# A change to a kernel

A Trainium2 kernel in Tile. Each change is traced through the code before it is run; then its result is given, and at the end why.

## The inputs

From the reference program:

~~~python
D_MODEL = 1024
BATCH = 1
SEQ = 512
DEPTH = 1
M_HEADS = 4
M_V_DIM = 128
M_QK_DIM = 64
M_CHUNK = 64
A_HEADS = 8
A_HEAD_DIM = 64
WINDOWS = (128, 512, 2048)
DILATIONS = (1, 4, 16)
ROT_DIM = A_HEAD_DIM // 4
ROPE_THETA = 500000.0
MIX_WIDTH = M_HEADS * M_V_DIM + A_HEADS * A_HEAD_DIM
IN_SPLITS = (M_HEADS * M_QK_DIM, M_HEADS * M_QK_DIM, M_HEADS * M_V_DIM, M_HEADS * M_V_DIM,
             4 * M_HEADS, A_HEADS * A_HEAD_DIM, A_HEADS * A_HEAD_DIM, A_HEADS * A_HEAD_DIM)
IN_COLS = sum(IN_SPLITS)
D_FF = 2816
N_MOD = 9
HALF_STEP = 0.5
EPS = 1e-6
NEG_INF = -1e30
DEPTH_2 = 2
RMS_EPS = 1e-6
LN_EPS = 1e-5
MIX_WIDTH_2 = D_MODEL
POOL_WIDTH = MIX_WIDTH_2 // 2
POOL_WINDOWS = (2, 4, 8, 16)
POOL_GROUPS = len(POOL_WINDOWS)
POOL_GROUP_DIM = POOL_WIDTH // POOL_GROUPS
SSM_WIDTH = MIX_WIDTH_2 - POOL_WIDTH
SSM_GROUP_DIM = 16
SSM_GROUPS = SSM_WIDTH // SSM_GROUP_DIM
SSM_STATE = 64
DT_MIN = 0.001
DT_MAX = 0.1
CONV_CHANNELS = D_MODEL
CONV_KERNEL = 31
def setup_inputs(seed=0):
    out = dict(first_inputs(seed))
    for name, value in second_inputs(seed + 1).items():
        if name != "x":
            out[name + "_2"] = value
    return out
def setup_inputs(seed=0):
    import zlib
    import numpy as np
    out = dict(_drawn_inputs(seed))
    spreads = {}
    factors = {'g_ffn1': 8.0,
     'g_mix': 7.428,
     'g_q': 8.0,
     'g_k': 8.0,
     'g_mh': 64.0,
     'g_ffn2': 8.0,
     'pool_scale_2': 3.244,
     'ssm_log_dt_2': 19.77,
     'ssm_a_re_2': 64.0,
     'ssm_a_im_2': 19.319,
     'ssm_b_re_2': 30.32,
     'ssm_b_im_2': 29.632,
     'ssm_c_re_2': 30.032,
     'ssm_c_im_2': 30.176,
     'conv_b_2': 4.371,
     'conv_ln_g_2': 2.742,
     'conv_ln_b_2': 8.0}
    for name, (base, spread) in spreads.items():
        noise = np.random.default_rng([zlib.crc32(name.encode()), seed]).standard_normal(out[name].shape)
        drawn = base * np.exp(spread * noise) if base else spread * noise
        out[name] = __import__('jax').numpy.asarray(drawn.astype(out[name].dtype))
    for name, factor in factors.items():
        out[name] = (out[name] * factor).astype(out[name].dtype)
    return out
~~~

## The kernel

This version passes the check below. Parts that the changes do not touch are left out, as marked.

~~~python
import math
from contextlib import ExitStack, contextmanager
import numpy as np
import concourse.bass as bass
import concourse.tile as tile
from concourse import mybir
F32 = mybir.dt.float32
F32R = mybir.dt.float32r
BF16 = mybir.dt.bfloat16
I32 = mybir.dt.int32
AF = mybir.ActivationFunctionType
ALU = mybir.AluOpType
AX = mybir.AxisListType
PSUM = bass.MemoryType.PSUM
P = 128
S = 512
D = 1024
NB = D // P
FF = 2816
NF = FF // P
EPS = 1e-6
NEG = -1e30
HALF = {None: slice(0, S), 0: slice(0, S // 2), 1: slice(S // 2, S)}
TB = {None: range(4), 0: range(2), 1: range(2, 4)}
BUFS = {"t": 10, "h": 16}
GF = 26
WR, WS = 4, 6
WA = 4
FIRST = 3
FIRST_PRIO = 300
H_LATER = 100
TAIL1, TAIL2, TAIL3 = 2, 3, 3
class Ctx:
    def __init__(self, tc, stack):
        self.tc = tc
        self.nc = tc.nc
        pool = lambda name, **kw: stack.enter_context(tc.tile_pool(name=name, **kw))
# ... lines 38 to 41 left out
        self.raws = pool("raws", bufs=4, side="right")
        self.blk = pool("blk", bufs=1, side="right")
        self.sm = pool("sm", bufs=16, side="right")
        self.acc = pool("acc", bufs=4, space=PSUM)
# ... lines 46 to 49 left out
    def name(self, s):
        self.n += 1
        return f"{s}{self.n}"
    def b(self, dt=F32, tag="t"):
        return (self.act if tag == "h" else self.blk).tile([P, S], dt, tag=tag, name=self.name(tag), bufs=BUFS[tag])
    @contextmanager
    def region(self, name, side="right", ring=False):
        with ExitStack() as st:
            open_ = lambda n, sd: st.enter_context(self.tc.tile_pool(name=n, bufs=1, side=sd))
            if ring:
                self.rings.append(open_(name + "g", "left"))
            p = open_(name, side)
            self.regions.append(p)
            yield p
            self.regions.pop()
            if ring:
                self.rings.pop()
    @property
    def X(self):
        return self.regions[-1]
    def xb(self, tag, bufs, dt=F32, pool=None):
        if tag == "g":
            pool = self.rings[-1]
        return (pool or self.X).tile([P, S], dt, tag=tag, name=self.name(tag), bufs=bufs)
    def xc(self, shape, name, dt=F32, pool=None):
        return (pool or self.X).tile(shape, dt, tag=name, name=name, bufs=1)
    def small(self, n, dt=F32):
        assert n <= 64
        t = self.sm.tile([P, 64], dt, tag="s", name=self.name("s"))
        return t[:, :n]
    def c(self, shape, name, dt=F32):
        return self.const.tile(shape, dt, tag=name, name=name)
    def pacc(self):
        return self.acc.tile([P, 512], F32, tag="acc", name=self.name("pa"))
    def paux(self):
        return self.aux.tile([P, 512], F32, tag="aux", name=self.name("px"))
    @contextmanager
    def later(self, n):
        with self.tc.high_priority(offset=-n):
            yield
def split(g, hi, lo, src, eng=None):
    g.nc.scalar.activation(hi, src, AF.Copy)
    (eng or g.nc.vector).tensor_tensor(lo, src, hi.bitcast(F32), ALU.subtract)
def load_w(g, src, kk, cols):
    nc = g.nc
    raw = g.raws.tile([P, S], F32, tag="wr", name=g.name("wr"), bufs=WR)
    hi = g.w.tile([P, S], F32R, tag="wh", name=g.name("wh"), bufs=WS)
    lo = g.w.tile([P, S], F32R, tag="wl", name=g.name("wl"), bufs=WS)
    n = kk * cols
    v = lambda t: t[:, :n].rearrange("p (k n) -> p k n", k=kk)
    nc.sync.dma_start(v(raw), src)
    split(g, hi[:, :n], lo[:, :n], raw[:, :n])
    return v(hi), v(lo)
def mm3(g, out, lh, ll, rh, rl, start, stop):
    nc = g.nc
    nc.tensor.matmul(out, lhsT=lh, rhs=rh, start=start, stop=False)
    nc.tensor.matmul(out, lhsT=lh, rhs=rl, start=False, stop=False)
    nc.tensor.matmul(out, lhsT=ll, rhs=rh, start=False, stop=stop)
def kview(w, r0, kk, c0, cols):
    return w[r0:r0 + kk * P, c0:c0 + cols].rearrange("(k p) n -> p k n", p=P)
def load_cols(g, w, kk, c0, cols, r0=0):
    out = []
    step = S // cols
    for k in range(0, kk, step):
        n = min(step, kk - k)
        hi, lo = load_w(g, kview(w, r0 + k * P, n, c0, cols), n, cols)
        out += [(hi[:, j, :], lo[:, j, :]) for j in range(n)]
    return out
def gemm(g, out, wk, act, m=None):
    n = len(wk)
    for k in range(n):
        wh, wl = wk[k]
        ah, al = act[k]
        mm3(g, out, wh, wl, ah, al, k == 0, k == n - 1)
def timed(ap):
    return ap.rearrange("p (c j) -> p j c", j=4)
def phased(ap):
    return ap.rearrange("p (j c) -> p j c", j=4)
def flip_blocks(g, src):
    p = g.paux()
    for i in range(4):
        s = slice(i * P, (i + 1) * P)
        g.nc.tensor.transpose(p[:, s], src[i], g.ident[:])
    return p
class Feed:
    def __init__(self, g, w, cols, act, ahead=2):
        self.g, self.w, self.cols, self.act = g, w, list(cols), act
        self.ready = []
        self.ahead = ahead
    def load(self):
        while self.cols and len(self.ready) < self.ahead:
            self.ready.append(load_cols(self.g, self.w, len(self.act), self.cols.pop(0), P))
    def next(self):
        self.load()
        wk = self.ready.pop(0)
        p = self.g.pacc()
        gemm(self.g, p[:], wk, self.act)
        self.load()
        return p
def fm_gemm(g, w, c0, act, bank=None):
    wk = load_cols(g, w, len(act), c0, P)
    p = bank() if bank else g.pacc()
    gemm(g, p[:], wk, act)
    return p
def fm_group(g, w, cols, act, n=NB):
    ps = [g.pacc() if i < 4 else g.paux() for i in range(len(cols))]
    for k0 in range(0, n, 4):
        wks = [load_cols(g, w, min(4, n - k0), c0, P, r0=k0 * P) for c0 in cols]
        steps = [(k, i) for k in range(k0, min(k0 + 4, n)) for i in range(len(cols))]
        for k, i in steps:
            mm3(g, ps[i][:], *wks[i][k - k0], *act[k], k == 0, k == n - 1)
    return ps
def halves_out(g, w, blocks, rows, r0, acts, evac):
    wks = [load_cols(g, w, rows, m * P, P, r0=r0) for m in blocks]
    ps = [g.pacc() for _ in blocks]
    for h in range(2):
        for m, p, wk in zip(blocks, ps, wks):
            s = HALF[h]
            gemm(g, p[:, s], wk, [(hi[:, s], lo[:, s]) for hi, lo in acts])
            evac(m, p, h)
def halves_in(g, wks, nrm, bank):
    ps = [bank() for _ in wks]
    for h in range(2):
        act = nrm.acts(h)
        steps = [(k, i) for k in range(NB) for i in range(len(wks))]
        if h:
            steps.sort(key=lambda s: s[1])
        for k, i in steps:
            mm3(g, ps[i][:, HALF[h]], *wks[i][k], *act[k], k == 0, k == NB - 1)
    return ps
def rsqrt_small(g, out, v, n, V=None):
    nc = g.nc
    V = V or nc.vector
    s = g.small(n)
    nc.scalar.activation(s, v, AF.Sqrt)
    r = g.small(n)
    nc.vector.reciprocal(r, s)
    q = g.small(n)
    nc.vector.scalar_tensor_tensor(q, r, -0.5, r, op0=ALU.mult, op1=ALU.mult)
    V.tensor_tensor(q, q, v, ALU.mult)
    nc.vector.scalar_tensor_tensor(out, q, 1.5, r, op0=ALU.add, op1=ALU.mult)
class SumSq:
    def __init__(self, g):
        self.g = g
        self.t = None
    def add(self, t, scale=1.0, h=None):
        g, nc = self.g, self.g.nc
        s = HALF[h]
        q = g.b()
        nc.scalar.activation(q[:, s], t[:, s], AF.Square, scale=scale)
        if self.t is None:
            self.t = q
        else:
            nc.vector.tensor_tensor(self.t[:, s], self.t[:, s], q[:, s], ALU.add)
    def phases(self):
        g = self.g
        p = g.paux()
        for j in range(4):
            g.nc.tensor.matmul(p[:, j:j + 1], lhsT=self.t[:, j::4], rhs=g.ones[:, :1], start=True, stop=True)
        return p[:, :4]
    def cols(self, h=None):
        g, nc = self.g, self.g.nc
        p = g.paux()
        blocks = TB[h]
        for j, i in enumerate(blocks):
            nc.tensor.matmul(p[:, j:j + 1], lhsT=self.t[:, i * P:(i + 1) * P], rhs=g.ones[:, :1], start=True, stop=True)
        return p[:, :len(blocks)]
def bcast_cols(g, r):
    p = g.paux()
    for i in range(r.shape[1]):
        g.nc.tensor.matmul(p[:, i * P:(i + 1) * P], lhsT=r[:, i:i + 1].to_broadcast([P, P]), rhs=g.ident[:], start=True, stop=True)
    return p
def rstd_cols(g, ss, eps=EPS, V=None):
    nc = g.nc
    n = ss.shape[1]
    v = g.small(n)
    (V or nc.vector).tensor_scalar(v, ss, 1.0 / D, eps, op0=ALU.mult, op1=ALU.add)
    r = g.small(n)
    rsqrt_small(g, r, v, n, V)
    return r
def sqrt_table(g):
    w = g.small(1)
    g.nc.scalar.activation(w, g.ones[:, :1], AF.Sqrt)
class ModNorm:
    def __init__(self, g, a, sh):
        self.g = g
        self.s = SumSq(g)
        self.a, self.sh = a, sh
        self.h = []
    def add(self, b, h=None):
        if b == 0:
            sqrt_table(self.g)
        self.s.add(self.g.x[b], h=h)
        if b == NB - 1:
            self.finish(h)
    def finish(self, h):
# ... lines 246 to 249 left out
        R = bcast_cols(g, rstd_cols(g, self.s.cols(h)))
# ... lines 251 to 258 left out
    def acts(self, h=None):
        s = HALF[h]
        return [(hi[:, s], lo[:, s]) for hi, lo in self.h]
# ... lines 262 to 264 left out
def flat(ap):
    return ap if len(ap.shape) == 1 else ap.rearrange("a b -> (a b)")
def row_load(g, ins, rows, eng=None):
    st = g.b()
    r = 0
    out = {}
    for nm, k in rows:
        (eng or g.nc.sync).dma_start(st[r:r + k, :P], flat(ins[nm]).rearrange("(r p) -> r p", p=P))
        out[nm] = (r, k)
        r += k
    return st, out
def row_cols(g, loaded, name):
    nc = g.nc
    st, out = loaded
    n = sum(k for _, k in out.values())
    p = g.paux()
    nc.tensor.transpose(p[:, :n], st[:n, :P], g.ident[:n, :n])
    t = g.c([P, n], name)
    nc.vector.tensor_copy(t[:], p[:, :n])
    return {nm: t[:, a:a + k] for nm, (a, k) in out.items()}
def setup(g, ins):
# ... lines 286 to 290 left out
    g.ident = g.c([P, P], "ident")
# ... lines 292 to 295 left out
    for i in range(4):
        t = g.X.tile([P, D], F32, tag="wa", name=g.name("xt"), bufs=WA)
# ... lines 298 to 315 left out
def after(g, t, dep):
    g.nc.vector.tensor_copy(t, dep)
def load_x(g, xt):
    nc = g.nc
    ss = g.small(4)
    for i in range(4):
        q = g.X.tile([P, D], F32, tag="ada", name=g.name("q"), bufs=2)
        nc.scalar.activation(q[:], xt[i][:], AF.Square, accum_out=ss[:, i:i + 1])
    r = rstd_cols(g, ss, V=nc.gpsimd)
    g.x = [g.res.tile([P, S], F32, tag=f"x{b}", name=f"x{b}") for b in range(NB)]
# ... lines 326 to 334 left out
    R = g.b()
    nc.scalar.activation(R[:], p[:], AF.Copy)
    return R
def pair_load(g, w, c0, k0):
    t = g.xb("g", GF)
    v = t[:].rearrange("p (k n) -> p k n", k=2)
    g.nc.sync.dma_start(v, kview(w, k0 * P, 2, c0, 256))
    return v
def ada_loads(g, ins, part):
    w = ins["w_ada"].rearrange("o d n -> (o d) n")
    sh, sc = [], []
    for k in range(0, NB, 2):
        for chunk, out in ((0, sh), (1, sc)):
            v = pair_load(g, w, chunk * D + part * 256, k)
            out += [v[:, 0, :], v[:, 1, :]]
    return sh, sc
def ada_part(g, tiles, part):
    nc = g.nc
    sh, sc = tiles
    acc = g.xb("adah", 2)[:, :256]
# ... lines 355 to 369 left out
def first_weights(g, w, k0):
    out = [[None] * 6 for _ in range(2)]
    for cols in ((0, P), (FF, FF + P), (2 * P, FF + 2 * P)):
# ... lines 373 to 379 left out
        hi = g.w.tile([P, S], F32R, tag="wh", name=g.name("wh"), bufs=WS)
        lo = g.w.tile([P, S], F32R, tag="wl", name=g.name("wl"), bufs=WS)
        split(g, hi[:], lo[:], raw[:])
        for i, c0 in enumerate(cols):
# ... lines 384 to 388 left out
def ada_steps(g, ins, chunk):
# ... lines 390 to 392 left out
    def step(k):
        if k == 0:
            st["acc"] = g.X.tile([P, D], F32, tag="ada", name=g.name("ada"), bufs=2)
        acc = st["acc"]
        t = g.X.tile([P, D], F32, tag="wa", name=g.name("wa"), bufs=WA)
# ... lines 398 to 419 left out
def modvec(g, i):
    return g.mod[:, 8 * i:8 * i + 8]
def scale_cols(g, name, gname, i):
    a = g.c([P, 8], name)
    g.nc.vector.scalar_tensor_tensor(a[:], modvec(g, i), 1.0, g.cols[gname], op0=ALU.add, op1=ALU.mult)
    return a
def half_gate(g, name, i):
    a = g.c([P, 8], name)
    g.nc.vector.tensor_scalar(a[:], modvec(g, i), 0.5, None, op0=ALU.mult)
    return a
def ffn(g, h, wgu, wdown, gate, side, after, cuts, rate=1, first=None, ring=0, side_later=0, nrm=None, tail=0):
# ... lines 431 to 436 left out
    def do_side(n):
        for _ in range(n):
            with g.later(side_later):
                next(side, None)
    def evac(m, p, h=None):
        s = HALF[h]
        nc.vector.scalar_tensor_tensor(g.x[m][:, s], p[:, s], gt[:, m:m + 1], g.x[m][:, s], op0=ALU.mult, op1=ALU.add)
        if f1 == NF:
            after(m, h)
    for f0, f1 in zip(cuts, cuts[1:]):
        gs = []
# ... lines 448 to 466 left out
        for m in range(n):
            wk = load_cols(g, wd, f1 - f0, m * P, P, r0=f0 * P)
            p = g.pacc()
            gemm(g, p[:], wk, gs)
            evac(m, p)
            do_side(1)
        if n < NB:
            halves_out(g, wd, range(n, NB), f1 - f0, f0 * P, gs, evac)
    do_side(1000)
def consts():
    return {"k_ident": np.eye(P, dtype=np.float32)}
def part1(g, ins, extra):
# ... lines 479 to 483 left out
    tiles = ada_loads(g, ins, 0)
    R = load_x(g, xt)
    def blocks(part):
        ada_part(g, tiles, part)
        for b in range(2 * part, 2 * part + 2):
            t = g.b()
            hi, lo = g.b(F32R, "h"), g.b(F32R, "h")
            sh = modvec(g, 0)[:, b:b + 1]
            nc.vector.scalar_tensor_tensor(t[:], g.x[b][:], g.a1[:, b:b + 1], R[:], op0=ALU.mult, op1=ALU.mult)
            nc.scalar.activation(hi[:], t[:], AF.Identity, bias=sh)
            nc.vector.scalar_tensor_tensor(lo[:], t[:], sh, hi[:].bitcast(F32), op0=ALU.add, op1=ALU.subtract)
            h.append((hi[:], lo[:]))
    ps = [g.pacc() if i < 4 else g.paux() for i in range(6)]
    for part in range(4):
        with g.later(-FIRST_PRIO if part else 0):
            blocks(part)
        if len(wk) <= part:
            wk.append(first_weights(g, wg, 2 * part))
        if part < 3:
# ... lines 503 to 505 left out
        if part == 3:
            steps.sort(key=lambda s: s[1])
        for k, i in steps:
            mm3(g, ps[i][:], *wk[part][k][i], *h[2 * part + k], part + k == 0, 2 * part + k == NB - 1)
    rows = []
    side = [lambda: rows.append(row_load(g, ins, ROWS1))]
    for ch in (2, 4, 3, 5, 7, 6, 8):
        side += ada_steps(g, ins, ch)
        if ch in extra:
            side.append(extra[ch])
        if ch == 2:
            side.append(lambda: g.cols.update(row_cols(g, rows[0], "cols1")))
    gates = []
    def gate():
        if not gates:
            gates.append(half_gate(g, "gt1", 2))
        return gates[0]
    nrm = ModNorm(g, lambda: g.a2, modvec(g, 3))
    def add(m, h):
        if m == 0:
            g.a2 = scale_cols(g, "a2", "g_mix", 4)
        nrm.add(m, h)
    ffn(g, h, ins["w_gu1"], ins["w_down1"], gate, (f() for f in side), add, (0, 11, 22), rate=2, first=ps, ring=GF, tail=TAIL1)
    return nrm
NP = 8
GM = 24
GATES_LATER = 200
GATE_K = 3
MH = 4
AH = 8
def rope_consts():
    inv = (np.float32(500000.0) ** (-2.0 * np.arange(8, dtype=np.float32) / 16)).astype(np.float32)
    ang = np.arange(S, dtype=np.float32)[:, None] * inv[None, :]
    a = ang.astype(np.float64)
    c, s = np.cos(a), np.sin(a)
    kc = np.concatenate([c, c], 1).reshape(4, P, 16).transpose(1, 0, 2)
    ks = np.concatenate([-s, s], 1).reshape(4, P, 16).transpose(1, 0, 2)
    return np.ascontiguousarray(kc, np.float32), np.ascontiguousarray(ks, np.float32)
MW = 896
def attn_mask():
    d = np.abs(np.arange(P)[:, None] + 384 - np.arange(MW)[None, :])
    n = (d <= 64).astype(np.int64) + ((d % 4 == 0) & (d <= 256)) + ((d % 16 == 0) & (d <= 1024))
    return np.where(n > 0, np.log(np.maximum(n, 1)), NEG).astype(np.float32)
def mix_consts():
    kc, ks = rope_consts()
    i = np.arange(P)
    tri = np.zeros((P, 2, P), np.float32)
    tri[:, 0, :] = np.where(i[:, None] > i[None, :], -NEG, 0.0)
    tri[:, 1, :] = np.where(i[:, None] < i[None, :], -NEG, 0.0)
    reset = np.ones((36, S), np.float32)
    reset[0:32, 0::P] = 0.0
    reset[32:36, P - 1::P] = 0.0
    return {"k_rc": kc, "k_rs": ks, "k_amask": attn_mask(), "k_tri": tri, "k_reset": reset}
def mix_loads(g, ins, pool):
    nc = g.nc
    xc = lambda shape, name, dt=F32: g.xc(shape, name, dt, pool)
    dep = modvec(g, 2)[:, 7:8]
    dma = nc.gpsimd.dma_start
# ... lines 564 to 566 left out
    g.rcs = [xc([P, 4, 16], "rc"), xc([P, 4, 16], "rs")]
    g.qkrow = {nm: xc([P, 32], nm + "row") for nm in ("g_q", "g_k")}
    g.qkcol = {nm: xc([P, 1], nm + "col") for nm in ("g_q", "g_k")}
    g.gbias = xc([P, 1], "gbias")
    after(g, g.amask[:, :1], dep)
# ... lines 572 to 587 left out
    for t, nm in zip(g.rcs, ("k_rc", "k_rs")):
        dma(t[:], ins[nm])
    for nm in ("g_q", "g_k"):
        v = flat(ins[nm])
        row = g.qkrow[nm]
# ... lines 593 to 598 left out
def mix_tables(g, pool):
# ... lines 600 to 610 left out
    for nm, f in (("g_q", 0.125), ("g_k", 1.0)):
        row, col = g.qkrow[nm], g.qkcol[nm]
# ... lines 613 to 615 left out
        tb = lambda c: row[:, None, c:c + 16].to_broadcast([P, 4, 16])
        nc.vector.scalar_tensor_tensor(tabc[:], rc[:], f, tb(0), op0=ALU.mult, op1=ALU.mult)
        nc.vector.scalar_tensor_tensor(tabs[:], rs[:], f, tb(16), op0=ALU.mult, op1=ALU.mult)
        if f != 1.0:
            c2 = xc([P, 1], nm + "col2")
            after(g, c2[:], dep)
            nc.vector.tensor_scalar(c2[:], col[:], f, None, op0=ALU.mult)
            for o in (0, 64):
                nc.vector.memset(c2[o:o + 16, :], 1.0)
            col = c2
        g.rope[nm] = (tabc, tabs, col)
    g.gmh = g.cols["g_mh"]
def load_pair(g, w, k, cols):
    raw = g.raws.tile([P, S], F32, tag="wr", name=g.name("wr"), bufs=WR)
    hi = g.w.tile([P, S], F32R, tag="wh", name=g.name("wh"), bufs=WS)
    lo = g.w.tile([P, S], F32R, tag="wl", name=g.name("wl"), bufs=WS)
    n = S // len(cols)
    for i, c0 in enumerate(cols):
        g.nc.sync.dma_start(raw[:, i * n:(i + 1) * n], w[k * P:(k + 1) * P, c0:c0 + n])
    split(g, hi[:], lo[:], raw[:])
    v = lambda t: t[:].rearrange("p (k n) -> p k n", k=1)
    return v(hi), v(lo)
def token_major(g, w, c0, h, evac, step=None):
    nc = g.nc
    ps = [g.pacc() for _ in range(4)]
    for k in range(NB):
        hi, lo = load_w(g, kview(w, k * P, 1, c0, 512), 1, 512) if isinstance(c0, int) else load_pair(g, w, k, c0)
        hh, hl = h[k]
        if k == GATE_K:
            g.mark = lo[:36, 0, :1].bitcast(F32)
        for tb in range(4):
            ts = slice(tb * P, (tb + 1) * P)
            mm3(g, ps[tb][:], hh[:, ts], hl[:, ts], hi[:, 0, :], lo[:, 0, :], k == 0, k == NB - 1)
        if step:
            step(k)
    for tb in range(4):
        evac(tb, ps[tb])
def qk_prep(g, w, c0, h, nm, stacked):
    nc = g.nc
    tabc, tabs, col = g.rope[nm]
    q4 = [g.xb("g", GM) for _ in range(4)]
    ss = g.small(32)
    def evac(tb, p):
        sq = g.b()
        nc.scalar.activation(sq[:], p[:], AF.Square)
        nc.vector.tensor_reduce(ss[:, tb * 8:tb * 8 + 8], sq[:].rearrange("p (h e) -> p h e", e=64), AX.X, ALU.add)
        nc.scalar.activation(q4[tb][:], p[:], AF.Copy)
    token_major(g, w, c0, h, evac)
    v = g.small(32)
    nc.vector.tensor_scalar(v, ss, 1.0 / 64, EPS, op0=ALU.mult, op1=ALU.add)
    r = g.small(32)
    rsqrt_small(g, r, v, 32)
    for tb in range(4):
        a = q4[tb][:].rearrange("p (h e) -> p h e", e=64)
        nc.vector.tensor_tensor(a, a, r[:, tb * 8:tb * 8 + 8, None].to_broadcast([P, 8, 64]), ALU.mult)
        m = g.b()
        v1 = m[:, 0:128].rearrange("p (h e) -> p h e", h=8)
        v2 = m[:, 128:256].rearrange("p (h e) -> p h e", h=8)
        nc.vector.tensor_tensor(v1, a[:, :, 0:16], tabc[:, tb, None, :].to_broadcast([P, 8, 16]), ALU.mult)
        nc.vector.tensor_tensor(v2[:, :, 0:8], a[:, :, 8:16], tabs[:, tb, None, 0:8].to_broadcast([P, 8, 8]), ALU.mult)
        nc.vector.tensor_tensor(v2[:, :, 8:16], a[:, :, 0:8], tabs[:, tb, None, 8:16].to_broadcast([P, 8, 8]), ALU.mult)
        nc.vector.tensor_tensor(a[:, :, 0:16], v1, v2, ALU.add)
    out = []
    yield out
    for b in range(4):
        p = g.paux()
        for tb in range(4):
            nc.tensor.transpose(p[:, tb * P:(tb + 1) * P], q4[tb][:, b * P:(b + 1) * P], g.ident[:])
        out += stacked_block(g, p, col) if stacked else crossed_block(g, p, col)
def wide(g, dt):
    return g.X.tile([P, 2 * S], dt, tag="v", name=g.name("v"), bufs=4)
def v_prep(g, w, c0, h):
    nc = g.nc
    out = []
    def evac(tb, p):
        t = wide(g, F32R)[:].rearrange("p (h a e) -> p h a e", h=AH, a=2)
        split(g, t[:, :, 0, :], t[:, :, 1, :], p[:].rearrange("p (h e) -> p h e", e=64))
        out.append(t)
    token_major(g, w, c0, h, evac)
    return out
def attn_scores(g, hd, q, k, den):
    nc = g.nc
    kh, kl = k[hd]
    sc = []
    mn = g.small(4)
    for tb in range(4):
        p = g.pacc()
        ts = slice(tb * P, (tb + 1) * P)
        one = slice(tb, tb + 1)
        nc.tensor.matmul(p[:], lhsT=q[hd][:, ts], rhs=kh[:], start=True, stop=False)
        nc.tensor.matmul(p[:], lhsT=q[hd][:, ts], rhs=kl[:], start=False, stop=True)
        t = g.b()
        d = 2 * tb + hd % 2
        nc.vector.tensor_tensor_reduce(t[:], p[:], g.amask[:, 384 - tb * P:384 - tb * P + S], -1.0, 3e38, op0=ALU.add, op1=ALU.min, accum_out=mn[:, one])
        nc.scalar.activation(t[:], t[:], AF.Exp, scale=-1.0, bias=mn[:, one], accum_out=den[:, d:d + 1])
        sc.append(t)
    return sc
def attn_values(g, hd, sc, v, dst):
    nc = g.nc
    po = (hd % 2) * 64
    ps = slice(po, po + 64)
    pts = []
    for sb in range(4):
        p = g.paux()
        for tb in range(4):
            nc.tensor.transpose(p[:, tb * P:(tb + 1) * P], sc[tb][:, sb * P:(sb + 1) * P], g.ident[:])
        hi, lo = g.xb("p", NP, F32R), g.xb("p", NP, F32R)
        split(g, hi[:], lo[:], p[:])
        pts.append((hi, lo))
    o = g.paux()
    for sb in range(4):
        vv = v[sb][:, hd, :, :].rearrange("p a e -> p (a e)")
        for i, pt in enumerate(pts[sb]):
            nc.tensor.matmul(o[:], lhsT=vv, rhs=pt[:], start=(sb == 0 and i == 0), stop=(sb == 3 and i == 1))
    nc.scalar.activation(dst[ps, :], o[64:, :], AF.Copy)
    nc.vector.tensor_tensor(dst[ps, :], dst[ps, :], o[:64, :], ALU.add)
def attn_pair(g, den, t):
    nc = g.nc
    rd = g.small(8)
    nc.vector.reciprocal(rd, den)
    rx = g.b()
    nc.gpsimd.tensor_copy(rx[:].rearrange("p (a e) -> p a e", e=64), rd[:, :, None].to_broadcast([P, 8, 64]))
    p = g.paux()
    for tb in range(4):
        ts = slice(tb * P, (tb + 1) * P)
        nc.tensor.matmul(p[:, ts], lhsT=rx[:, ts], rhs=g.ident[:], start=True, stop=True)
    nc.vector.tensor_tensor(t[:], t[:], p[:], ALU.mult)
    hi, lo = g.b(F32R, "h"), g.b(F32R, "h")
    split(g, hi[:], lo[:], t[:])
    return hi[:], lo[:]
def attention(g, q, k, v):
    out = []
    den = [g.small(8) for _ in range(AH // 2)]
    sc = attn_scores(g, 0, q, k, den[0])
    for hd in range(AH):
        nxt = attn_scores(g, hd + 1, q, k, den[(hd + 1) // 2]) if hd + 1 < AH else None
        if hd % 2 == 0:
            o = g.xb("g", GM)
        attn_values(g, hd, sc, v, o)
        if hd % 2:
            out.append(attn_pair(g, den[hd // 2], o))
        sc = nxt
    return out
def stacked_block(g, p, scale):
    nc = g.nc
    out = []
    for r in (slice(0, 64), slice(64, P)):
        t = g.xb("g", GM, F32R)
        f = scale if isinstance(scale, float) else scale[r, :]
        nc.scalar.activation(t[:64, :], p[r, :], AF.Copy, scale=f)
        nc.vector.scalar_tensor_tensor(t[64:, :], p[r, :], f, t[:64, :].bitcast(F32), op0=ALU.mult, op1=ALU.subtract)
        out.append(t)
    return out
def crossed_block(g, p, scale, tag="h"):
    nc = g.nc
    out = []
    for r in (slice(0, 64), slice(64, P)):
        hi, x = g.xb("g", GM, F32R), (g.b(F32R, "h") if tag == "h" else g.xb("g", GM, F32R))
        f = scale if isinstance(scale, float) else scale[r, :]
        nc.gpsimd.memset(hi[64:, :].bitcast(F32), 0.0)
        nc.scalar.activation(hi[:64, :], p[r, :], AF.Copy, scale=f)
        nc.scalar.activation(x[64:, :], p[r, :], AF.Copy, scale=f)
        nc.vector.scalar_tensor_tensor(x[:64, :], p[r, :], f, hi[:64, :].bitcast(F32), op0=ALU.mult, op1=ALU.subtract)
        out.append((hi, x))
    return out
class Gates:
    pass
def gate_weights(g, w, c0):
    nc = g.nc
    raw = g.w.tile([P, NB, 16], F32, tag="wg", name="wgr", bufs=1)
    nc.sync.dma_start(raw[:], kview(w, 0, NB, c0, 16))
    gw = []
    for half in range(2):
        t = [g.w.tile([P, S], F32R, tag=tg, name=g.name("g" + tg), bufs=WS) for tg in ("wh", "wl")]
# ... lines 790 to 797 left out
def mlstm_gates(g, p):
    nc = g.nc
    R = 36
    def t(nm):
        return (g.b() if nm in ("li", "lfx", "lfa", "e1", "e2", "e3", "en", "u") else g.xb("g", GM))[:R]
    li, x, a = t("li"), t("lfx"), t("lfa")
    nc.scalar.activation(li[:], p[0:R, :], AF.Identity, bias=g.gbias[0:R, :])
    nc.scalar.activation(x[:], p[64:64 + R, :], AF.Identity, bias=g.gbias[64:64 + R, :])
    nc.scalar.activation(a[:], x[:], AF.Abs)
    nc.scalar.activation(a[:], a[:], AF.Exp, scale=-1.0)
    nc.scalar.activation(a[:], a[:], AF.Ln, bias=1.0)
    nc.vector.scalar_tensor_tensor(x[:], x[:], 0.0, a[:], op0=ALU.min, op1=ALU.subtract)
    bc, u, M = t("bc"), t("u"), t("M")
    F_, B_ = slice(0, 4), slice(32, 36)
# ... lines 812 to 814 left out
    nc.vector.tensor_tensor_scan(bc[B_, ::-1], g.reset[B_, ::-1], x[B_, ::-1], 0.0, op0=ALU.mult, op1=ALU.add)
    nc.vector.tensor_tensor(u[:], li[:], bc[:], ALU.subtract)
    bt = g.small(4)
    nc.vector.memset(bt, 0.0)
# ... lines 819 to 848 left out
    G = Gates()
# ... lines 850 to 852 left out
    ident = g.xc([R, R], "identg")
    nc.gpsimd.tensor_copy(ident[:, :1], G.gate)
    nc.gpsimd.tensor_copy(ident[:], g.ident[:R, :R])
    for half, rows in ((0, (u, e1)), (1, (e2, e3, en))):
# ... lines 857 to 872 left out
        for kk in [kk for kk, vv in G.c.items() if isinstance(vv, tuple) and vv[0] == half]:
            i = G.c[kk][1]
            G.c[kk] = t2[:, i * R:(i + 1) * R]
def mlstm_head(g, hd, G, q, k, v1, hm, ss):
    nc = g.nc
    ex = []
    for d in range(2):
        row = d * 32 + hd
        pb, pd = g.paux(), g.paux()
        for pp, last in ((pb, True), (pd, False)):
            nc.tensor.matmul(pp[:], lhsT=g.sel[:, row:row + 1].to_broadcast([P, P]), rhs=G.m[:], start=True, stop=last)
        nc.tensor.matmul(pd[:], lhsT=g.identb[:], rhs=g.tri[:, d, None, :].to_broadcast([P, 4, P]), start=False, stop=True)
        es = []
        for j in range(4):
            e = g.xb("p", NP)
            js = slice(j * P, (j + 1) * P)
            nc.scalar.activation(e[:, js], pd[:, js], AF.Exp, scale=-1.0, bias=G.c["u", j][:, row:row + 1])
            for i in (range(j + 1, 4) if d == 0 else range(j)):
                iss = slice(i * P, (i + 1) * P)
                nc.scalar.activation(e[:, iss], pb[:, iss], AF.Exp, scale=-1.0, bias=G.c[f"e{abs(i - j)}", j][:, row:row + 1])
            es.append(e)
        ex.append(es)
    yield
    qh, ql = q[hd]
    for j in range(4):
        p = g.pacc()
        js = slice(j * P, (j + 1) * P)
        nc.tensor.matmul(p[:], lhsT=k[hd][:, js], rhs=qh[:], start=True, stop=False)
        nc.tensor.matmul(p[:], lhsT=k[hd][:, js], rhs=ql[:], start=False, stop=True)
        for d, r in ((0, slice(j * P, S)), (1, slice(0, (j + 1) * P))):
            nc.vector.tensor_tensor(ex[d][j][:, r], ex[d][j][:, r], p[:, r], ALU.mult)
    for tb in range(4):
        ts = slice(tb * P, (tb + 1) * P)
        po_ = g.paux()
        o = po_[:, :258].rearrange("p (d n) -> p d n", d=2)
        for d in range(2):
            js = range(tb + 1) if d == 0 else range(tb, 4)
            for j in js:
                nc.tensor.matmul(o[:, d, :], lhsT=ex[d][j][:, ts], rhs=v1[j][:, hd, :], start=(j == js[0]), stop=(j == js[-1]))
        rd = g.small(2)
        en = G.c["en", tb][:, hd:hd + 33:32]
        nc.vector.scalar_tensor_tensor(rd, o[:, :, 128], -1.0, en, op0=ALU.mult, op1=ALU.max)
        nc.vector.tensor_tensor(rd, rd, o[:, :, 128], ALU.max)
        nc.vector.reciprocal(rd, rd)
        dst = hm[tb][:, hd * P:(hd + 1) * P]
        nc.vector.tensor_scalar(dst, o[:, 0, 0:128], rd[:, 0:1], None, op0=ALU.mult)
        nc.vector.scalar_tensor_tensor(dst, o[:, 1, 0:128], rd[:, 1:2], dst, op0=ALU.mult, op1=ALU.add)
        sq = g.b()
        nc.scalar.activation(sq[:, :P], dst, AF.Square, accum_out=ss[:, tb * 4 + hd:tb * 4 + hd + 1])
def mixer1(g, ins, nrm, gate, after):
    nc = g.nc
    w = ins["w_in"].rearrange("o d n -> (o d) n")
    pg, *pk = halves_in(g, [gate_weights(g, w, 1536)] + [load_cols(g, w, NB, 256 + i * P, P) for i in range(2)], nrm, g.pacc)
    h = nrm.acts()
    gates = mlstm_gates(g, pg)
    mk = [t for p in pk for t in stacked_block(g, p, 0.125)]
    mq = [t for i in range(2) for t in crossed_block(g, fm_gemm(g, w, i * P, h, g.paux), 1.0, "g")]
    with g.later(GATES_LATER):
        G = next(gates)
    v1 = [wide(g, F32)[:, :4 * 129].rearrange("p (h e) -> p h e", h=4) for _ in range(4)]
    for t in v1:
        nc.vector.memset(t[:, :, 128:129], 1.0)
    def evac_v(tb, p):
        nc.scalar.activation(v1[tb][:, :, 0:128], p[:].rearrange("p (h e) -> p h e", h=4), AF.Copy)
    token_major(g, w, 512, h, evac_v)
    G.gate = g.mark
    next(gates, None)
    hm = [g.xb("g", GM) for _ in range(4)]
    ss = g.small(16)
    heads = [mlstm_head(g, i, G, mq, mk, v1, hm, ss) for i in range(4)]
    def advance(i):
        next(heads[i], None)
        if i < 3:
            next(heads[i + 1], None)
    next(heads[0])
    advance(0)
    qp = qk_prep(g, w, 1552, h, "g_q", True)
    q = next(qp)
    advance(1)
    gs = []
    def evac_o(tb, p):
        s = g.xb("g", GM)
        nc.scalar.activation(s[:], p[:], AF.Sigmoid)
        gs.append(s)
    token_major(g, w, 1024, h, evac_o)
    next(qp, None)
    advance(2)
    kp = qk_prep(g, w, 2064, h, "g_k", False)
    k = next(kp)
    advance(3)
    vv, r = g.small(16), g.small(16)
    nc.vector.tensor_scalar(vv, ss, 1.0 / P, EPS, op0=ALU.mult, op1=ALU.add)
    rsqrt_small(g, r, vv, 16)
    for tb in range(4):
        for hd in range(4):
            c = slice(hd * P, (hd + 1) * P)
            nc.vector.scalar_tensor_tensor(hm[tb][:, c], hm[tb][:, c], r[:, tb * 4 + hd:tb * 4 + hd + 1], gs[tb][:, c], op0=ALU.mult, op1=ALU.mult)
    v = v_prep(g, w, 2576, h)
    next(kp, None)
    act = []
    for b in range(4):
        p = g.paux()
        for tb in range(4):
            nc.tensor.transpose(p[:, tb * P:(tb + 1) * P], hm[tb][:, b * P:(b + 1) * P], g.ident[:])
        hi, lo = g.b(F32R, "h"), g.b(F32R, "h")
        nc.scalar.activation(hi[:], p[:], AF.Copy, scale=g.gmh[:, b:b + 1])
        nc.vector.scalar_tensor_tensor(lo[:], p[:], g.gmh[:, b:b + 1], hi[:].bitcast(F32), op0=ALU.mult, op1=ALU.subtract)
        act.append((hi[:], lo[:]))
    act += attention(g, q, k, v)
    wo = ins["w_out"].rearrange("o d n -> (o d) n")
    def evac(m, p, h=None):
        s = HALF[h]
        nc.vector.scalar_tensor_tensor(g.x[m][:, s], p[:, s], gate[:, m:m + 1], g.x[m][:, s], op0=ALU.mult, op1=ALU.add)
        after(m, h)
    for m, p in enumerate(fm_group(g, wo, [i * P for i in range(4)], act)):
        evac(m, p)
    for m in range(4, NB - TAIL2):
        evac(m, fm_gemm(g, wo, m * P, act))
    halves_out(g, wo, range(NB - TAIL2, NB), NB, 0, act, evac)
MAGIC = 12582912.0
LOG2E = 1.4426950408889634
LN2H = 0.693145751953125
LN2L = 1.428606765330187e-06
TPI = (6.28125, 0.0019350051879882812, 3.01991598196e-07)
S5_BETWEEN = ((2, 1), (5, 3, 4), (8, 6, 7), (11, 9, 10))
S5P = ''
NQ = 16
CT = 4
NCH = S // CT
def expf(g, out, z, n):
    nc = g.nc
    c, k, f, q = g.small(n), g.small(n), g.small(n), g.small(n)
    V = nc.vector
    V.tensor_scalar(c, z, -87.3, 88.3, op0=ALU.max, op1=ALU.min)
    V.tensor_scalar(k, c, LOG2E, MAGIC, op0=ALU.mult, op1=ALU.add)
    V.tensor_scalar(k, k, -MAGIC, None, op0=ALU.add)
# ... lines 1009 to 1021 left out
def cmul(g, outr, outi, a, b, n):
    nc = g.nc
    (ar, ai), (br, bi) = a, b
    t1, t2 = g.small(n), g.small(n)
    V = nc.vector
    V.tensor_tensor(t1, ar, br, ALU.mult)
    V.tensor_tensor(t2, ai, bi, ALU.mult)
    t3, t4 = g.small(n), g.small(n)
    V.tensor_tensor(t3, ar, bi, ALU.mult)
    V.tensor_tensor(t4, ai, br, ALU.mult)
    V.tensor_tensor(outr, t1, t2, ALU.subtract)
    V.tensor_tensor(outi, t3, t4, ALU.add)
class Ssm:
    def __init__(self, pool):
        self.pool = pool
        self.blocks = []
def ssm_consts():
    t = np.ones((P, 4, 16), np.float32)
    for i, w in enumerate((2, 4, 8, 16)):
        t[:, i, :w] = w / np.arange(1, w + 1, dtype=np.float32)
    return {"k_pos": t}
def ssm_cols(g, ins, m):
    nc = g.nc
    V = nc.vector
# ... lines 1046 to 1082 left out
    nc.scalar.activation(sh, r, AF.Sin, scale=0.5)
# ... lines 1084 to 1096 left out
    den, kr, ki, t = g.small(16), g.xc([P, 16], "kr", pool=m.pool), g.xc([P, 16], "ki", pool=m.pool), g.small(16)
# ... lines 1098 to 1114 left out
    for _ in range(2):
# ... lines 1116 to 1128 left out
    V = nc.vector
# ... lines 1130 to 1170 left out
def ssm_bc(g, ins, m):
    nc = g.nc
    V = nc.vector
# ... lines 1174 to 1202 left out
def blockdiag(g, dst, j, src, pw, b, conj_neg):
    nc = g.nc
    V = nc.vector
    q = slice(4 * b, 4 * b + 4)
    xr, xi = src[:, 0, q, :], src[:, 1, q, :]
    H = (slice(0, 64), slice(64, 128))
# ... lines 1209 to 1226 left out
def ssm_block(g, b, m):
    nc = g.nc
    V = nc.vector
    v5 = lambda t: t[:].rearrange("p (q j g h) -> p q j g h", q=4, j=4, g=2)
    pw = lambda j: (m.pr[:, j - 1, :], m.pi[:, j - 1, :])
    Q = [g.b(), g.b()]
# ... lines 1233 to 1256 left out
    T = g.xb("T", 4, pool=m.pool)
# ... lines 1258 to 1270 left out
    O = [g.xb("O", 8, pool=m.pool), g.xb("O", 8, pool=m.pool)]
# ... lines 1272 to 1277 left out
def ssm_prep(g, ins, m):
    yield from ssm_cols(g, ins, m)
    yield from ssm_bc(g, ins, m)
    for b in range(4):
        yield from ssm_block(g, b, m)
def s5_flip(g, b, Z):
    U = g.xb("U", 2)
    g.nc.scalar.activation(U[:], flip_blocks(g, [Z[:, b, q, :] for q in range(4)])[:], AF.Copy)
    return U
def s5_in(g, b, U, m):
    nc = g.nc
    V = nc.vector
# ... lines 1290 to 1323 left out
        c0 = slice(q * P, (q + 1) * P - 1)
# ... lines 1325 to 1332 left out
    hi, lo = g.xb("O", 8, F32R, pool=m.pool), g.xb("O", 8, F32R, pool=m.pool)
    split(g, hi[:], lo[:], p[:])
    return hi[:], lo[:]
def pool_block(g, i, u, pw, pos):
    nc = g.nc
    V = nc.vector
    w = 2 << i
    a = u
    for k in range(i + 1):
        sft = 1 << k
        o = g.b()
        E = nc.gpsimd if "p" in S5P else V
# ... lines 1345 to 1355 left out
def evac_scaled(g, R, p, t=None):
    t = t or g.b()
    g.nc.vector.tensor_tensor(t[:], p[:], R, ALU.mult)
    return t
def scaled_input(g, cols, b, by_time=False):
    nc = g.nc
    hi, lo = g.b(F32R, "h"), g.b(F32R, "h")
    c = cols[:, b:b + 1]
    x = timed(g.x[b][:]) if by_time else phased(g.x[b][:])
    nc.scalar.activation(phased(hi[:]), x, AF.Copy, scale=c)
    nc.vector.scalar_tensor_tensor(phased(lo[:]), x, c, phased(hi[:].bitcast(F32)), op0=ALU.mult, op1=ALU.subtract)
    return hi[:], lo[:]
class EvenNorm:
    def __init__(self, g):
        self.g = g
        self.s1, self.s2 = SumSq(g), SumSq(g)
        self.u = []
        self.ge = g.c([P, 8], "gfen")
        g.nc.vector.tensor_tensor(self.ge[:], g.cols["g_final"], g.cols["even_norm_2"], ALU.mult)
    def add(self, b, h=None):
        g = self.g
        self.u.append(scaled_input(g, self.ge, b, True))
        self.s1.add(g.x[b])
        self.s2.add(g.x[b], scale=g.cols["g_final"][:, b:b + 1])
# ... lines 1380 to 1393 left out
def out_blocks(g, w, act, after, tail=0):
    def evac(m, p, h=None):
        s = HALF[h]
        g.nc.vector.tensor_tensor(g.x[m][:, s], g.x[m][:, s], p[:, s], ALU.add)
        after(m, h)
    for m, p in enumerate(fm_group(g, w, [i * P for i in range(4)], act)):
        evac(m, p)
    for m in range(4, NB - tail):
        evac(m, fm_gemm(g, w, m * P, act))
    if tail:
        halves_out(g, w, range(NB - tail, NB), NB, 0, act, evac)
def even(g, ins, nrm, m, after):
    nc = g.nc
    V = nc.vector
# ... lines 1408 to 1414 left out
    Z = g.X.tile([P, 4, 4, P], F32, tag="Z", name="Z", bufs=1)
    zv = Z[:].rearrange("p b q (j h) -> p (b q) j h", j=4)
    feed = Feed(g, w, [i * P for i in range(4)] + [1024 + j * P for j in range(8)], u5)
    def evac_u(j, p):
        nc.scalar.activation(zv[:, :, j, :], p[:].rearrange("p (a h) -> p a h", h=32), AF.Copy, scale=rc[:, j:j + 1])
# ... lines 1420 to 1424 left out
    def u_block(i):
        u = g.b()
        p = feed.next()
        V.tensor_tensor(timed(u[:]), phased(p[:]), phased(R5[:]), ALU.mult)
        pools.append(pool_block(g, i, u, pw, pos))
        next(pools[i])
    def z_block(j):
        t = evac_scaled(g, R5[:], feed.next(), g.xb("sz", 4) if j >= 4 else None)
        nc.scalar.activation(t[:], t[:], AF.Silu)
        if j < 4:
            yp.append(next(pools[j]))
            V.tensor_tensor(yp[j][:], yp[j][:], t[:], ALU.mult)
        else:
            sz.append(t)
    def block(f):
        (u_block if f < 4 else z_block)(f if f < 4 else f - 4)
    U = s5_flip(g, 0, Z)
    block(0)
    st = s5_in(g, 0, U, m)
    for b in range(1, 5):
# ... lines 1445 to 1447 left out
        if b < 4:
            U = s5_flip(g, b, Z)
        block(first)
        nxt = s5_in(g, b, U, m) if b < 4 else None
# ... lines 1452 to 1459 left out
        hi, lo = (g.xb("win", 8, F32R, pool=m.pool) for _ in range(2))
# ... lines 1461 to 1469 left out
        hi, lo = g.xb("T", 4, F32R, pool=m.pool), g.xb("yp", 4, F32R)
# ... lines 1471 to 1474 left out
TAPS = 31
ODD_PLAN = "f0 f1 P6 f2 G6 f3 C6 G7 P4 O6 C7 G4 z0 O7 C4 G5 z1 z2 O4 C5 z3 O5 z4".split()
GP = 4
DV = 2
DP = 8
DT = 2
LB = 4
NI = 36
PE_BLOCKS = (4, 5, 6, 7)
TAP_LATER = 200
MU_SUM = (6,0,7,1,4)
Z1, MUP = 5, 6
ZR = 6
LN_EPS = 1e-5
class PlainNorm:
    def __init__(self, g, cols):
        self.g = g
        self.s = SumSq(g)
        self.u = []
        self.c = cols
    def add(self, b, h=None):
        self.u.append(scaled_input(self.g, self.c, b))
        self.s.add(self.g.x[b])
    def finish(self):
        g, nc = self.g, self.g.nc
        r = rstd_cols(g, self.s.cols())
        R = g.xc([P, S], "R6")
        nc.scalar.activation(R[:], bcast_cols(g, r)[:], AF.Copy)
        return R, r
def odd_consts():
    m = (np.arange(P)[:, None] % 32 == np.arange(32)[None, :]).astype(np.float32)
    return {"k_i32": m}
# ... lines 1507 to 1537 left out
def conv_dve(g, b, gp, cs):
    nc = g.nc
    c = g.xb("cn", 2)
    nc.vector.tensor_scalar(c[:], gp[:, 0:S], g.cw[:, 0, b:b + 1], g.cols["conv_b_2"][:, b:b + 1], op0=ALU.mult, op1=ALU.add)
    for k in range(1, TAPS):
        yield
        nc.vector.scalar_tensor_tensor(c[:], gp[:, k:k + S], g.cw[:, k, b:b + 1], c[:], op0=ALU.mult, op1=ALU.add)
    o = cs[b] = g.xb("c", 8)
    nc.scalar.activation(phased(o[:]), timed(c[:]), AF.Copy)
def conv_flip(g, b, Z):
    nc = g.nc
    G = g.X.tile([P, 4, 8 + P], F32, tag="G", name=g.name("G"), bufs=2)
    nc.gpsimd.memset(G[:, :, :8], 0.0)
    p = flip_blocks(g, [Z[:, b % 2, q, :] for q in range(4)])
    nc.scalar.activation(G[:, :, 8:], p[:].rearrange("p (q c) -> p q c", q=4), AF.Copy)
    return G
def conv_pe(g, b, G):
    nc = g.nc
    p = g.pacc()
    for q in range(4):
        L = g.X.tile([P, NI, 32], F32, tag="L", name=g.name("L"), bufs=LB)
# ... lines 1559 to 1566 left out
def conv_out(g, b, t):
    p = flip_blocks(g, [t[:, (3 - j) * P:(4 - j) * P] for j in range(4)])
    c = g.xb("c", 8)
    g.nc.scalar.activation(c[:], p[:], AF.Identity, bias=g.cols["conv_b_2"][:, b:b + 1])
    return c
def odd(g, ins, nrm, after):
    nc = g.nc
    V = nc.vector
# ... lines 1575 to 1579 left out
    def drip(n):
        with g.later(TAP_LATER):
            while n and taps:
                if next(taps[0], 0) == 0:
                    taps.pop(0)
                n -= 1
    def fm_block(b):
        pg = feed.next()
        s = evac_scaled(g, R6[:], pg)
        nc.scalar.activation(s[:], s[:], AF.Sigmoid)
        V.tensor_tensor(s[:], s[:], R6[:], ALU.mult)
        pv = feed.next()
        gp = g.X.tile([P, 30 + S], F32, tag="gp", name=g.name("gp"), bufs=GP)
        V.memset(gp[:, :30], 0.0)
        V.tensor_tensor(timed(gp[:, 30:]), phased(s[:]), phased(pv[:]), ALU.mult)
        taps.append(conv_dve(g, b, gp, cs))
    def pair(b):
        Z = g.X.tile([P, 2, 4, P], F32, tag="Z", name=g.name("Z"), bufs=2)
        zv = Z[:].rearrange("p b q (j h) -> p (b q) j h", j=4)
        def evac(j, p):
            s = g.b()
            nc.scalar.activation(s[:, :256], p[:, :256], AF.Sigmoid, scale=rc[:, j:j + 1])
            v = lambda t: t.rearrange("p (a h) -> p a h", h=32)
            V.scalar_tensor_tensor(zv[:, :, j, :], v(p[:, 256:]), rc[:, j:j + 1], v(s[:, :256]), op0=ALU.mult, op1=ALU.mult)
        token_major(g, w, (D + b * P, b * P), u6, evac, lambda k: drip(DT))
        return Z
# ... lines 1606 to 1608 left out
    def z_block(b):
        t = evac_scaled(g, R6[:], feed.next(), g.xb("sz", 8))
        nc.scalar.activation(t[:], t[:], AF.Silu)
        sz.append(t)
        drip(DV)
    Gs = {}
    def step(op, b):
        if op == "f":
            fm_block(b)
# ... lines 1618 to 1647 left out
    R = bcast_cols(g, rstd_cols(g, ss.cols(), LN_EPS))
# ... lines 1649 to 1656 left out
        hi, lo = g.b(F32R, "h"), g.b(F32R, "h")
# ... lines 1658 to 1662 left out
    def __init__(self, g, out):
        self.g = g
        self.s = SumSq(g)
        self.o = [[g.xb("o", 8) for _ in range(2)] for _ in range(4)]
        self.pending = None
        self.out = out.rearrange("o (t i) d -> (o i) t d", t=P)
# ... lines 1669 to 1697 left out
    def finish(self, h):
        g, nc = self.g, self.g.nc
        r = rstd_cols(g, self.s.cols(h))
        for n, i in enumerate(TB[h]):
            for j in range(2):
                o = self.o[i][j]
                if j:
                    nc.vector.tensor_scalar(o[:], o[:], r[:, n:n + 1], None, op0=ALU.mult)
                else:
                    nc.scalar.activation(o[:], o[:], AF.Copy, scale=r[:, n:n + 1])
                nc.sync.dma_start(self.out[i, :, j * S:(j + 1) * S], o[:])
def all_consts():
    d = {"k_ident": np.eye(P, dtype=np.float32)}
    for f in (mix_consts, ssm_consts, odd_consts):
        d.update(f())
    return d
PREP_LATER = 100
# ... lines 1715 to 1727 left out
            def side():
                yield from odd_setup(g, ins)
                yield from ssm_prep(g, ins, m)
# ... lines 1731 to 1738 left out
def kernel(**inputs):
# ... lines 1740 to 1745 left out
    for name, a in data.items():
        arrays["in_" + name] = a
        aps[name] = nc.dram_tensor("in_" + name, a.shape, mybir.dt.from_np(a.dtype), kind="ExternalInput").ap()
    out = nc.dram_tensor("out_0", (1, S, D), F32, kind="ExternalOutput").ap()
# ... lines 1750 to 1754 left out
~~~

## The check

Each version is built for the chip and then run in the instruction-level simulator with its race detector on. The run must end, and the outputs must be finite and agree with the reference within bounds. A version can fail by a data race, a semaphore race, a deadlock, NaN or inf, wrong values, a read of memory that it has not written, or a refusal by the build. The simulator fills memory that was never written with NaN and refuses most reads of bytes that still belong to an earlier tile. Tile gives a tile its slot at its first write; tiles of one tag take their slots in the order in which the code first writes them, while other ready work may be reordered; a deadlock over slots is found when the kernel is built. The race detector takes semaphore waits and drains, with what follows from them, as order. Queue order serves between TensorE's matmuls and transposes, except in the row-tile case below; on another engine it does not order a compute instruction's write after an earlier compute instruction's read, whatever the distance. It also counts as data races, when nothing orders them, two engines on one PSUM bank and 32-partition quadrant, reads included; two matmuls from different row tiles of one tiling mode into one bank and quadrant; and two Pool instructions in which different Q7 cores both read or both write the same 16 partitions, the cores being counted from each operand's start partition. A wait on an engine's compute instruction covers its earlier compute instructions. Most reads of SBUF or PSUM bytes last written under another tensor's name are refused, padding included.

## Change 1, to the kernel above

~~~diff
--- before.py
+++ after.py
@@ -533,6 +533,7 @@
 GATE_K = 3
 MH = 4
 AH = 8
+EARLY = 1
 def rope_consts():
     inv = (np.float32(500000.0) ** (-2.0 * np.arange(8, dtype=np.float32) / 16)).astype(np.float32)
     ang = np.arange(S, dtype=np.float32)[:, None] * inv[None, :]
@@ -681,25 +682,27 @@
         p = g.paux()
         for tb in range(4):
             nc.tensor.transpose(p[:, tb * P:(tb + 1) * P], q4[tb][:, b * P:(b + 1) * P], g.ident[:])
-        out += stacked_block(g, p, col) if stacked else crossed_block(g, p, col)
+        out += stacked_block(g, p, col) if stacked else crossed_block(g, p, col, "g")
+        if not stacked:
+            yield
 def wide(g, dt):
     return g.X.tile([P, 2 * S], dt, tag="v", name=g.name("v"), bufs=4)
-def v_prep(g, w, c0, h):
+def v_prep(g, w, c0, h, step):
     nc = g.nc
     out = []
     def evac(tb, p):
         t = wide(g, F32R)[:].rearrange("p (h a e) -> p h a e", h=AH, a=2)
         split(g, t[:, :, 0, :], t[:, :, 1, :], p[:].rearrange("p (h e) -> p h e", e=64))
         out.append(t)
-    token_major(g, w, c0, h, evac)
+    token_major(g, w, c0, h, evac, step)
     return out
-def attn_scores(g, hd, q, k, den):
+def attn_scores(g, hd, q, k, den, bank):
     nc = g.nc
     kh, kl = k[hd]
     sc = []
     mn = g.small(4)
     for tb in range(4):
-        p = g.pacc()
+        p = bank()
         ts = slice(tb * P, (tb + 1) * P)
         one = slice(tb, tb + 1)
         nc.tensor.matmul(p[:], lhsT=q[hd][:, ts], rhs=kh[:], start=True, stop=False)
@@ -743,18 +746,19 @@
     hi, lo = g.b(F32R, "h"), g.b(F32R, "h")
     split(g, hi[:], lo[:], t[:])
     return hi[:], lo[:]
-def attention(g, q, k, v):
+def attention(g, q, k, v, den, early, between):
     out = []
-    den = [g.small(8) for _ in range(AH // 2)]
-    sc = attn_scores(g, 0, q, k, den[0])
+    ready = list(early)
     for hd in range(AH):
-        nxt = attn_scores(g, hd + 1, q, k, den[(hd + 1) // 2]) if hd + 1 < AH else None
+        while len(ready) <= min(hd + 1, AH - 1):
+            n = len(ready)
+            ready.append(attn_scores(g, n, q, k, den[n // 2], g.pacc))
         if hd % 2 == 0:
             o = g.xb("g", GM)
-        attn_values(g, hd, sc, v, o)
+        attn_values(g, hd, ready[hd], v, o)
         if hd % 2:
             out.append(attn_pair(g, den[hd // 2], o))
-        sc = nxt
+        between(hd)
     return out
 def stacked_block(g, p, scale):
     nc = g.nc
@@ -937,7 +941,7 @@
     token_major(g, w, 512, h, evac_v)
     G.gate = g.mark
     next(gates, None)
-    hm = [g.xb("g", GM) for _ in range(4)]
+    hm = [g.xb("hm", 4) for _ in range(4)]
     ss = g.small(16)
     heads = [mlstm_head(g, i, G, mq, mk, v1, hm, ss) for i in range(4)]
     def advance(i):
@@ -949,36 +953,43 @@
     qp = qk_prep(g, w, 1552, h, "g_q", True)
     q = next(qp)
     advance(1)
-    gs = []
-    def evac_o(tb, p):
-        s = g.xb("g", GM)
-        nc.scalar.activation(s[:], p[:], AF.Sigmoid)
-        gs.append(s)
-    token_major(g, w, 1024, h, evac_o)
+    kp = qk_prep(g, w, 2064, h, "g_k", False)
+    k = next(kp)
     next(qp, None)
     advance(2)
-    kp = qk_prep(g, w, 2064, h, "g_k", False)
-    k = next(kp)
     advance(3)
+    v = v_prep(g, w, 2576, h, None)
     vv, r = g.small(16), g.small(16)
     nc.vector.tensor_scalar(vv, ss, 1.0 / P, EPS, op0=ALU.mult, op1=ALU.add)
     rsqrt_small(g, r, vv, 16)
-    for tb in range(4):
+    def evac_o(tb, p):
+        s = g.b()
+        nc.scalar.activation(s[:], p[:], AF.Sigmoid)
         for hd in range(4):
             c = slice(hd * P, (hd + 1) * P)
-            nc.vector.scalar_tensor_tensor(hm[tb][:, c], hm[tb][:, c], r[:, tb * 4 + hd:tb * 4 + hd + 1], gs[tb][:, c], op0=ALU.mult, op1=ALU.mult)
-    v = v_prep(g, w, 2576, h)
-    next(kp, None)
-    act = []
-    for b in range(4):
-        p = g.paux()
-        for tb in range(4):
-            nc.tensor.transpose(p[:, tb * P:(tb + 1) * P], hm[tb][:, b * P:(b + 1) * P], g.ident[:])
-        hi, lo = g.b(F32R, "h"), g.b(F32R, "h")
-        nc.scalar.activation(hi[:], p[:], AF.Copy, scale=g.gmh[:, b:b + 1])
-        nc.vector.scalar_tensor_tensor(lo[:], p[:], g.gmh[:, b:b + 1], hi[:].bitcast(F32), op0=ALU.mult, op1=ALU.subtract)
-        act.append((hi[:], lo[:]))
-    act += attention(g, q, k, v)
+            nc.vector.scalar_tensor_tensor(hm[tb][:, c], hm[tb][:, c], r[:, tb * 4 + hd:tb * 4 + hd + 1], s[:, c], op0=ALU.mult, op1=ALU.mult)
+    den = [g.small(8) for _ in range(AH // 2)]
+    early = []
+    def during_o(i):
+        next(kp, None)
+        if i >= 4 and len(early) < EARLY:
+            early.append(attn_scores(g, len(early), q, k, den[0], g.paux))
+    token_major(g, w, 1024, h, evac_o, during_o)
+    def memory():
+        act = []
+        for b in range(4):
+            p = g.paux()
+            for tb in range(4):
+                nc.tensor.transpose(p[:, tb * P:(tb + 1) * P], hm[tb][:, b * P:(b + 1) * P], g.ident[:])
+            hi, lo = g.b(F32R, "h"), g.b(F32R, "h")
+            nc.scalar.activation(hi[:], p[:], AF.Copy, scale=g.gmh[:, b:b + 1])
+            nc.vector.scalar_tensor_tensor(lo[:], p[:], g.gmh[:, b:b + 1], hi[:].bitcast(F32), op0=ALU.mult, op1=ALU.subtract)
+            act.append((hi[:], lo[:]))
+            yield act
+    mem = memory()
+    act = [None]
+    rest = attention(g, q, k, v, den, early, lambda hd: act.__setitem__(0, next(mem)) if hd >= AH - 4 else None)
+    act = act[0] + rest
     wo = ins["w_out"].rearrange("o d n -> (o d) n")
     def evac(m, p, h=None):
         s = HALF[h]
~~~

### Trace

1. The hunks, in the diff's order.
 - `EARLY = 1` is added.
 - `qk_prep`: the crossed form now puts `x` in tag "g" instead of "h", and yields after each block.
 - `v_prep` takes a `step`; `attn_scores` takes a `bank`.
 - `attention` receives `den`, the early scores and a `between` callback.
 - `hm` moves from tag "g" to its own tag "hm" with 4 slots.
 - The k projection moves ahead of `next(qp, None)`, and v follows `advance(3)`.
 - The sigmoid projection comes last; its product with `hm` sits in `evac_o`, using a "t" tile `s`.
 - k's blocks and one score set run inside that projection's `step`.
 - The `memory` generator makes the first four `act` pairs during heads 4 to 7.

2. The generator `kp`. The first `next(kp)` runs `token_major`, the rotation and `yield out`. In `during_o`, `next(kp, None)` at i=0 runs block 0 and yields, at i=1 block 1, at i=2 block 2, at i=3 block 3. At i=4 it ends and returns None; i=5 to 7 stay harmless. `k` is the same list object as `out`, so it holds two entries after i=0 and eight after i=3. The early call at i=4 reads `k[0]`, already present. For `qp` (stacked) no extra yield is taken, so `next(qp, None)` fills all 8 q tiles as it did. Names and counts agree.

3. Does tag "g", with 24 slots, run out in the new order? After `advance(1)`, heads 0 and 1 have finished their matmuls on `mk` and `mq`. What remains is mk 2 plus mq 4 = 6. `q4` for q is 4 and `q4` for k is 4, giving 14. The stacked blocks add 2 each, 8 in all: 22. The gate tiles allocated in the left-out part of `mlstm_gates` cannot be counted, but `hm` (4) and the old `gs` (4) no longer stand in this tag. The old order reached 6+4+4+4+6=24 at this place. This point is looser than before by the printed counts.

4. The same tag during the o projection. `advance(2)` and `advance(3)` are emitted earlier, so mk and mq can all be released. Live are q 8 and k's `q4` 4. Blocks 0, 1, 2 add 4 each (hi and x for two heads): 16, 20, 24. Block 3 needs 4 more. Its four transposes are emitted first; they read the k `q4` tiles for the last time and write a PSUM tile, needing no "g" slot. Their completion frees 4 slots, and the memset and copies of block 3 then take them: 24 again. No circular wait arises.

5. The next "g" tile is `o` at head 0, the 25th against q 8 and k 16. Before `attn_values(0)` the code emits scores 0 (early) and scores 1. These are the last readers of q[0], q[1], k[0] and k[1], which frees 2+4=6 slots. None of those score instructions needs an "o" tile. So `o` gets a slot; later ones at heads 2, 4, 6 find still more released.

6. Tag "h" has 16 slots. `nrm.h` is assumed to occupy up to 16 as eight hi/lo pairs, read until the last `token_major`. That is where k's old `x` in "h" would have blocked, since k's blocks now precede the end of that projection; the `"g"` argument closes exactly this. After the o projection h is dead. Attention pairs produce 2 tiles at heads 1, 3, 5, 7, and `memory` 2 tiles at heads 4, 5, 6, 7: total 16, all held for the output projection. It fits with none spare.

7. Tag "t" has 10 slots. The early set holds 4 exponentials through `evac_o`. The four `s` tiles bring it to 8 at most, and each `s` is released by its DVE products. Scores 1 then makes 4 held plus 4. At head 1, scores 2 take those released by `attn_values(0)`, and `rx` is the ninth. Every tile waited on has its readers earlier in the code.

8. PSUM. The o projection holds four `acc` tiles until its evac, so `bank = g.paux` keeps early scores out of that tag. Were they on `pacc`, their first writes would wait for evacuations that follow step 7; that is avoided. `paux` tiles of blocks 0 to 3 are evacuated by ACT and DVE into slots shown available in step 4, and each early score by DVE into "t". The aux count is in left-out lines, yet each such tile is consumed without a later tile being needed. Two score matmuls each write a whole tile, `start=True` then `stop=True`, so no other group opens in that bank. The Trainium skill's PSUM page says a first matmul clears the written bits of its whole bank over its quadrants; separate live tiles keep the groups apart here.

9. Does `attention` compute the same thing? At hd=0 `ready` has 1, and the loop appends scores 1. At hd=3 it appends scores 4 into den[2]. At hd=7 `min(8, 7)=7` and length 8, so nothing is appended. Columns d=2*tb+hd%2 fill all eight of each den before `attn_pair`. `between` calls `next(mem)` at hd 4 to 7: four calls, four pairs, and the yielded list is the same object, so `act[0]` has 4 entries. `act[0] + rest` preserves memory rows first, then attention. The lambda sees the outer `act`; `memory` owns a local one.

10. `hm` dependencies. Each column block of each `hm[tb]` is written by the four heads, with `ss` alongside; `vv` and `r` follow `advance(3)`. `evac_o` multiplies by `s[:, c]` with all 512 columns written by the sigmoid. `memory` transposes come after in code, so Tile orders them. The "v" tag: `v1` is last read in head 3, before `v_prep` now as before. `x` is fully written, rows 64 up by ACT and rows below by DVE; `hi` rows 64 up by the Pool memset, all of them starting at partition 64, so the core mapping does not vary between them.

11. Space. "hm" adds 4 × 2048 = 8 KiB to the region; "g" keeps 24. The constant pools and setup tables are partly left out, so the total cannot be formed. This is a residual risk for a refusal. The small tag (16): `ss`, `r`, four `den` at most and `mn` stay below the count by what is printed.

12. Weighing. No printed line yields a race, an unwritten read or a changed value. The riskiest new access is block 3 of k taking "g" slots at a full 24; the line closing it is the transpose loop before `crossed_block(g, p, col, "g")`, which frees `q4`. Remaining doubt is space and the hidden gate tiles. The forecast is a pass.

Verdict before the run: it passes the check (chance of passing: 77 in 100).

### Result

The version passed the check.

## Why change 1 passed

A near version deadlocked:

~~~text
DeadlockException: Deadlock detected!
Tile pa1099_5141 (needed by I-5142, InstMatmult from kernel.py::905) is waiting for a slot of tag 'acc' of pool 'acc' (bufs=4); all of that tag's slots are held by pa1089_5101, pa1090_5102, pa1091_5103, pa1092_5104.
Tile v1133_5325 (needed by I-5326, InstActivation from kernel.py::91) is waiting for a slot of tag 'v' of pool 'mix' (bufs=4); all of that tag's slots are held by v848_4076, v849_4077, v850_4078, v851_4079.
[cut]
~~~

From that version to this one:

~~~diff
--- before.py
+++ after.py
@@ -534,5 +534,4 @@
 MH = 4
 AH = 8
-V_STEP = 1
 EARLY = 1
 def rope_consts():
@@ -959,5 +958,6 @@
     next(qp, None)
     advance(2)
-    v = v_prep(g, w, 2576, h, lambda i: advance(3) if i == V_STEP else None)
+    advance(3)
+    v = v_prep(g, w, 2576, h, None)
     vv, r = g.small(16), g.small(16)
     nc.vector.tensor_scalar(vv, ss, 1.0 / P, EPS, op0=ALU.mult, op1=ALU.add)
~~~

The easiest place to break was the order of the fourth head against the v projection. The near version ran `advance(3)` inside that projection, at `V_STEP = 1`. By then `token_major` held four `pacc()` tiles, and tag "acc" has `bufs=4`: the message lists pa1089 to pa1092 as holders.

The second half of `mlstm_head` also asks `p = g.pacc()`. That is the waiting pa1099: the six numbers after pa1092 go to the two `load_w` calls of `k` 0 and 1, and the next name is taken in `advance(3)`. The four banks come free only after `evac`, whose `split` writes a `wide` tile. The message shows v1133 waiting there for tag 'v', with v848 to v851 holding all four slots; these are the `v1` tiles, the only four `wide` tiles made before `v_prep`. Their last readers are head 3's matmuls with `rhs=v1[j][:, hd, :]`, which need the scores held up by pa1099. The ring closes on itself.

In this version `advance(3)` stands before `v = v_prep(g, w, 2576, h, None)`. Head 3 takes and returns its banks first, its reads release `v1`, and the evacuations then get "v" slots. The early scores avoid the same trap in the last projection by taking `g.paux`. The rule, slots by first write in code order within a tag, comes from the check's text; that the tiles here are held until their last reader is inferred from the message.

On a chip. No chip run of this version is shown, and a pass in the simulator leaves that open.

The trace in hindsight. The forecast was right. Step 10 holds the deciding fact, `v1` last read in head 3 before `v_prep`, but gives it a clause and does not join it to the "acc" banks; step 8 tests those only for the early scores. Step 12 ranks block 3 of k as riskiest, while the near run points to this order.

Step 3 is false in "8 in all: 22": block 3's transposes release q's four `q4` tiles before its two outputs are written, so by the printed counts, gate tiles aside, the peak is 14+6=20, then at most 18.

Step 6 is false in saying that k's old `x` in "h" would have blocked: `step(k)` comes after the last matmuls on `h[k]`, so on its own assumption of eight pairs each block of k would find that pair's two slots released for its two `x` tiles.

Step 6 also rests on an assumed size of `nrm.h`, and steps 3, 8 and 11 on left-out gate tiles, aux count and pools. The pass settles space and slots for this build.

To carry over. When a head or other callback moves into a projection that holds all slots of a PSUM tag, check whether it asks for that tag, and whether the projection's evacuation needs slots whose last readers are in that callback.
